# A change to a kernel

A Trainium2 kernel in raw Bass. Each change is traced through the code before it is run; then its result is given, and at the end why.

## The inputs

From the reference program:

~~~python
D_MODEL = 1024
BATCH = 1
SEQ = 512
DEPTH = 2
CHUNK = 64
N_META = 16
EPS = 1e-6
GLA_HEADS = 4
GLA_DV = D_MODEL // 2 // GLA_HEADS
GLA_DK = GLA_DV // 2
GLA_LOWRANK = 16
GLA_TAU = 16.0
FOX_DH = 64
FOX_HEADS = D_MODEL // 2 // FOX_DH
Q_BLOCK = 128
FORGET_BIAS_INIT = 4.0
D_FF = 128 * (-(-8 * D_MODEL // (3 * 128)))
CONV_W = 3
GLA_WIDTH = GLA_HEADS * GLA_DV
FOX_WIDTH = FOX_HEADS * FOX_DH
MIX_WIDTH = GLA_WIDTH + FOX_WIDTH
IN_SIZES = (GLA_HEADS * GLA_DK, GLA_HEADS * GLA_DK, GLA_WIDTH, GLA_WIDTH, GLA_LOWRANK,
            FOX_WIDTH, FOX_WIDTH, FOX_WIDTH, FOX_HEADS)
N_IN = sum(IN_SIZES)
DEPTH_2 = 1
N_HEADS = 8
HEAD_DIM = 128
ATTN_WIDTH = N_HEADS * HEAD_DIM
N_IDX_HEADS = 8
IDX_DIM = 64
TOPK_MAX = 256
CONV_WIDTH = D_MODEL
CONV_K = 3
D_FF_2 = ((8 * D_MODEL // 3 + 255) // 256) * 256
IDX_SCALE = (N_IDX_HEADS ** -0.5) * (IDX_DIM ** -0.5)
PROJ_WIDTH = int(sum(_PROJ_SIZES))
PROJ_SPLITS = [int(s) for s in np.cumsum(_PROJ_SIZES)[:-1]]
def setup_inputs(seed=0):
    out = dict(first_inputs(seed))
    for name, value in second_inputs(seed + 1).items():
        if name != "x":
            out[name + "_2"] = value
    return out
def setup_inputs(seed=0):
    import zlib
    import numpy as np
    out = dict(_drawn_inputs(seed))
    spreads = {}
    factors = {'gla_norm': 3.904, 'norm_mix_g_2': 2.725, 'norm_ffn_g_2': 11.273, 'norm_final_g_2': 8.027}
    for name, (base, spread) in spreads.items():
        noise = np.random.default_rng([zlib.crc32(name.encode()), seed]).standard_normal(out[name].shape)
        drawn = base * np.exp(spread * noise) if base else spread * noise
        out[name] = __import__('jax').numpy.asarray(drawn.astype(out[name].dtype))
    for name, factor in factors.items():
        out[name] = (out[name] * factor).astype(out[name].dtype)
    return out
~~~

## The kernel

This version passes the check below. Parts that the changes do not touch are left out, as marked.

~~~python
from collections import deque
from contextlib import ExitStack
from itertools import zip_longest
import numpy as np
import concourse.bass as bass
from concourse import mybir
F32 = mybir.dt.float32
F32R = mybir.dt.float32r
BF16 = mybir.dt.bfloat16
ALU = mybir.AluOpType
ACT = mybir.ActivationFunctionType
AX = mybir.AxisListType
D = 1024
L = 528
NM = 16
# ... lines 16 to 25 left out
NW = 2
WMAX = 11 * 128
QSCALE = 128 ** -0.5
IDX_SCALE = (8 ** -0.5) * (64 ** -0.5)
# ... lines 30 to 47 stand in the diff
    return out
def tiles():
    out = []
    def fm(role, name, layer, c0, nk=8, k0=0, cols=128):
        out.append(((name, layer, k0, nk, [(c0, cols)]), role))
    def tm(role, name, layer, c0, cols):
        step = 1024 // cols
        for k in range(0, 8, step):
# ... lines 56 to 65 stand in the diff
        gates = ("w_in", l, 0, 8, [(3088, 8), (1536, 16), (None, 8)]), ("ffglr", l)
        if l:
            out.append(gates)
        fm(("gq", l, 0), "w_in", l, 0)
# ... lines 70 to 87 left out
        for half in range(2):
            gated(l, half, ("w_up", l, 0), ("w_up", l, DFF), ("up", l), ((0,), (1,), ("up", l)))
            for j in range(8):
                fm(("down", l, half, j), "w_down", l, 128 * j, nk=11, k0=11 * half)
# ... lines 92 to 114 left out
    for half in range(2):
        gated(2, half, ("w_up_2", 0, 0), ("w_gate_2", 0, 0), ("u2",), ((), (), ("g2",)))
        for j in range(8):
            fm(("d2", half, j), "w_down_2", 0, 128 * j, nk=11, k0=11 * half)
# ... lines 119 to 146 left out
ROLE = [role for _, role in PLAN]
SIZE = [nk * sum(n for _, n in cols) for (_, _, _, nk, cols), _ in PLAN]
WIDE = [sum(n for _, n in cols) for (_, _, _, _, cols), _ in PLAN]
AT = {role: i for i, role in enumerate(ROLE)}
TOKEN_MAJOR = ("gk", "gv", "fv", "vv")
PARTS = {"ki": FULL, "cu": TAPS, "cc": TAPS, "dk": FULL}
REALS = ("qi", "cb", "gb", "yc", "dq", "ga", "ya", "mo", "u2", "g2", "d2")
def parts_of(role):
    if role[0] in REALS or role[:2] == ("down", 1):
        return REAL
    if role[:2] == ("up", 1):
        return TAPS
    return PARTS.get(role[0], FULL)
def places():
    place, was, early, n, first, run = {}, {}, {}, 0, 0, 0
    last, k = [-1] * (NW * WMAX), 0
    for i, role in enumerate(ROLE):
        if role[0] in ("out", "ffglr"):
            continue
        if role[0] == "seven":
            if ROLE[i - 1][0] != "seven":
                first, run = i, 1
                while ROLE[i + run][0] == "seven":
                    run += 1
                k = 0 if n % 2 == 0 else 3
            elif i - first == run // 2:
# ... lines 173 to 177 left out
        size = 512 if role[0] == "seven" else WMAX
        before = max(last[at:at + size])
        if before >= 0:
            was[i] = before
        if ROLE[i - 1][0] == "seven" and role[0] != "seven":
            early[i] = [max(last[at + c:at + min(c + 512, SIZE[i])]) for c in (0, 512, 1024)]
        last[at:at + size] = [i] * size
    return place, was, early
def raw_places():
    at, lay, read, ring, count, n, freed = {}, {}, {}, {}, {}, 0, -1
    last = [-1] * RAW
    for i, role in enumerate(ROLE):
# ... lines 190 to 193 left out
        lay[i] = {c for c in last[n:n + size] if c >= 0}
# ... lines 195 to 197 left out
        last[n:n + size] = [i] * size
        n += size
    return at, lay, read, ring, count
def weight_places():
    entries, at, sums_at, made, ready, size, sums = [], {}, {}, [], {}, 0, 0
    for i, (entry, role) in enumerate(PLAN):
        if role[0] != "seven":
# ... lines 205 to 207 left out
        elif ROLE[i - 1][0] != "seven":
            f, half, first = role[1:4]
            pairs = range(first, 11)
            block = 65536 * len(pairs)
            blocks = {}
            for p in (1, 5, 2, 3):
                blocks[p] = size, False
                for jj in pairs:
                    entries.append(PLAN[AT["seven", f, half, jj, p]][0])
                    if p != 5:
                        at[AT["seven", f, half, jj, p]] = size
                    size += 65536
            own = blocks[5]
            for p, (base, more) in SUMS:
                base = own if p == 7 else blocks[base]
                more = own if p == 5 else blocks[more]
                for of, add in (base, False), (more, True):
                    for q in range(4):
                        made.append((sums + q * block // 4, block // 4, (of[0] + q * block // 4, of[1]), add))
                blocks[p] = sums, True
                for jj in pairs:
                    c = AT["seven", f, half, jj, p]
                    at[c], ready[c] = sums, len(made)
                    sums += 65536
    return entries, at, made, ready, sums
PLACE, WAS, EARLY = places()
RAWAT, RAWLAY, RAWREAD, RING, LOADED = raw_places()
ENTRIES, WEIGHT_AT, MADE, READY, SUMS_SIZE = weight_places()
def schedule():
    steps = []
    state = {"split": 0, "next": 0, "spread": False, "made": 0, "work": 0, "rested": 2, "piece": 0}
    rests, held, todo = [], [], deque()
    done = set()
    def step(*what):
        steps.append(what)
# ... lines 243 to 251 left out
            state["split"] += state["piece"] == 0
        return out
    def background(i):
# ... lines 255 to 261 stand in the diff
        i = state["next"]
        state["next"] += 1
        background(i)
        drain()
# ... lines 266 to 268 left out
        if state["spread"]:
            for pair in zip_longest(later, splits):
                todo.extend(x for x in pair if x)
        else:
            todo.extend(splits + later)
            drain()
        return i
    def drip():
        if todo:
            what = todo.popleft()
            step(*what)
            if what[0] == "rest" and what[2] == REST_PARTS.get(ROLE[what[1]][0], 1) - 1:
                after_rest(what[1])
# ... lines 282 to 284 left out
    def flush():
        drain()
        todo.extend(("rest", i, q) for i in rests for q in range(REST_PARTS.get(ROLE[i][0], 1)))
        rests.clear()
        drain()
    def after_rest(i):
        role = ROLE[i]
        done.add(role)
        if role[0] == "down" and role[2] == 1:
# ... lines 294 to 300 left out
        elif role[0] == "d2" and role[1] == 1:
# ... lines 302 to 316 left out
    def fm(hook=None, at=1, hold=False, before={}, early=()):
        i = take()
        for what in early:
            drip()
            step(*what)
        if early:
            let_go()
        nk = PLAN[i][0][3]
        for k in range(nk):
            if hook and k == at:
                step(*hook)
            if k in before:
                step(*before[k])
            step("mm", i, k, k + 1)
            if k < nk - 1:
                yield
        held.append(i)
        if not hold:
            let_go()
        yield
    def tm(hook=None):
        name = ROLE[state["next"]][0]
# ... lines 339 to 350 left out
    def run(fg, bg=(), rate=lambda: 1.0):
        due, back, alive = 0.0, iter(bg), True
        for _ in fg:
            drip()
            due += rate()
            while alive and due >= 1.0:
                due -= 1.0
                try:
                    if next(back) == "blocked":
                        due = 0.0
                except StopIteration:
                    alive = False
        flush()
        for _ in back:
            pass
# ... lines 366 to 371 stand in the diff
            if ROLE[i - 1][0] != "seven":
                flush()
            state["next"] += 1
# ... lines 375 to 380 stand in the diff
            step({1: "p1st", 2: "c11", 5: "p5th", 6: "u2nd", 7: "c22", 3: "c12", 4: "c21"}[p], f, half, jj)
            if p == 3 and f < 2:
                pieces.append(("conv7", f, half, jj, 1))
            if p == 4:
                pieces.extend([("conv7", f, half, jj, 0)] if f < 2 else [])
                pieces.extend(("%s7" % what, f, half, jj) for what in ("silu", "gate", "hidh", "hidl"))
            yield
        while pieces:
            step(*pieces.popleft())
        yield
    def operands(f):
        halves = [(kind + "7", f, p) for kind, p in (
            ("high", 1), ("high", 2), ("low", 1), ("high", 4), ("low", 2), ("high", 5), ("low", 4), ("high", 6), ("low", 5),
            ("high", 7), ("low", 6), ("high", 3), ("low", 7), ("low", 3))]
        return [dict(enumerate((("norm7", f, j) for j in range(8)), 2)),
# ... lines 396 to 401 stand in the diff
        state["split"] += 1
    def attention(l):
        step("zeros", l)
        state["spread"] = True
        whole = AT["whole", l, 6]
        late = []
        def fg():
            if l:
                first = take()
# ... lines 411 to 414 left out
                yield from fm(before={1: ("ffsel", l), 3: ("evac", first), 5: ("evac", first + 1)})
            else:
                yield from fm(hold=True)
                first = take()
                step("ffp", l)
                step("ffc", l)
                yield from fm(hook=("rms", ("attn", l)), at=6, before={7: ("ffsel", l)}, hold=True)
                held.insert(1, first)
# ... lines 423 to 426 left out
            for _ in range(4):
                yield from fm()
            for role in ("gr", 0), ("gr", 1), ("fk", 2), ("fq", 2), ("gr", 2), ("gr", 3), ("fk", 3), ("fq", 3):
                assert ROLE[state["next"]] == (role[0], l, role[1])
# ... lines 431 to 434 left out
                if role == ("fk", 3):
                    assert ("mix", 1) in done
                    yield from fm(before={2: ("mixin", l, 0), 5: ("mixin", l, 1)})
                elif role == ("fq", 3):
                    late.append(("mixin", l, 4))
                    assert ("mix", 4) in done
                    yield from fm(before={3: ("mixin", l, 2), 6: ("mixin", l, 3)})
# ... lines 442 to 446 left out
            yield from fm(before={1: ("mixin", l, 5)})
            for _ in range(5):
# ... lines 449 to 458 left out
            state["next"] += 1
# ... lines 460 to 464 left out
        def bg():
# ... lines 466 to 501 left out
            for _ in range(3):
                yield
            for w in range(18):
# ... lines 505 to 528 left out
                if i == 3 and w < 16:
                    step("fmeta", l, w)
                    if w == 10:
                        assert ("out of", ("fq", l, 3)) in done
                        for what in late:
                            step(*what)
# ... lines 535 to 560 left out
        for j in range(6):
            i = state["next"]
            state["next"] += 1
# ... lines 564 to 574 left out
    def ffn_conv(l):
        step("pads", l)
        def fg():
            for half in range(2):
                if half:
                    yield from seven()
                else:
                    yield from fm(hold=True, before={k: ("add", ("ffn", l), k) for k in range(1, 8)})
                    yield from fm(hook=("rms", ("ffn", l)), at=5)
                    for _ in range(20):
                        yield from fm()
                made = [] if half else operands(l)
                for j in range(8):
                    yield from fm(before=made[j] if j < len(made) else {})
# ... lines 589 to 591 left out
    def index_and_conv():
        step("idxpads")
        state["spread"] = True
        def fg():
            yield from fm(hook=("rmsmid",), at=7, hold=True)
            yield from fm(early=[("midln",), ("midexp",)], before={4: ("rmsend",)})
            for j in range(1, 4):
                yield from fm(before={3: ("iw",)} if j == 2 else {})
            for _ in range(24):
# ... lines 601 to 606 left out
            for _ in range(16):
                yield from fm()
        base = state["next"]
        def bg():
            while ("qi", 3) not in done or state["next"] < base + 6:
# ... lines 612 to 625 left out
    def heads():
        state["spread"] = True
        def fg():
# ... lines 629 to 635 left out
            for _ in range(8 - GATES, 8):
# ... lines 637 to 659 left out
    def plain(n):
        def fg():
            for _ in range(n):
                yield from fm()
        run(fg())
# ... lines 665 to 680 stand in the diff
        i = take()
        for k in range(11):
            step("mmhalf", i, 0, k)
        step("last", 0)
# ... lines 685 to 690 left out
        step("last", 1)
# ... lines 692 to 719 left out
    def mix():
        for _ in range(16):
# ... lines 722 to 763 left out
SQ_ADD = square_adds()
def banks():
    out, g = {}, 0
    for i, role in enumerate(ROLE):
        if role[0] == "seven":
            first = AT[role[:4] + (1,)]
            if i == first:
                out[i], g = g, 1 - g
            else:
                out[i] = out[first]
# ... lines 774 to 778 left out
        if role[0] not in TOKEN_MAJOR:
# ... lines 780 to 785 left out
SUMS_IN = count_of(("norm7", "sum7"))
def tapped():
    out = {}
    for what in STEPS:
        if what[0] == "rest" and ROLE[what[1]][0] == "up":
            _, l, half, jj, which = ROLE[what[1]]
            out[nth7(l, half, jj), which] = len(out) + 1
        elif what[0] == "conv7":
            out[nth7(*what[1:4]), what[4]] = len(out) + 1
    return out
def first_of_stage(role):
    return (role[0] == "ki" or (role[0] == "gq" and role[2] == 0) or role[:1] + role[2:] in (("part", 0), ("whole", 6))
            or (role[0] == "up" and role[2:] == (0, 0, 0)) or (role[0] in ("down", "d2") and role[-1] == 0)
            or (role[0] in ("yc", "ya", "mo") and role[1] == 0) or role == ("u2", 0, 0))
# ... lines 800 to 813 left out
def flat(ap):
    return ap.rearrange("p a b -> p (a b)")
def hid_nth(role):
    if role[0] in ("up", "down"):
# ... lines 818 to 825 left out
class Signals:
    def __init__(self, nc, ctx):
# ... lines 828 to 834 left out
        self.chunk = new("chunk")
# ... lines 836 to 861 left out
        self.sums_dve, self.seven_in, self.seven_lo = new("sums_dve"), new("seven_in"), new("seven_lo")
        self.mid_sum = new("mid_sum")
        self.last, self.sq_half = new("last"), new("sq_half")
        self.k_lo, self.q_lo = new("k_lo"), new("q_lo")
        self.la, self.kd, self.state, self.mix_gla, self.gated_mix = new("la"), new("kd"), new("state"), new("mix_gla"), new("gated_mix")
# ... lines 867 to 873 left out
        self.final_pool, self.made = new("final_pool"), new("made")
        self.consts, self.pool, self.sel, self.meta_pool = new("consts"), new("pool"), new("sel"), new("meta_pool")
        self.kzero, self.idxzero, self.vzero = new("kzero"), new("idxzero"), new("vzero")
OWN, LYING = {1: 0, 2: 1, 5: 2, 6: 3}, {7: 0, 4: 1, 3: 2, 8: 3}
class Memory:
    def __init__(self, nc, ctx, nvec):
        def sb(name, shape, dt=F32, c=ctx):
            return c.enter_context(nc.sbuf_tensor(name, shape, dt))
        self.hT = sb("hT", [128, 8, L])
        self.aH = sb("aH", [128, 8, L], F32R)
        with ExitStack() as c1:
            low = sb("low", [128, 8 * L], F32, c1)
# ... lines 886 to 897 left out
        self.after = sb("after", [128, 128])
# ... lines 899 to 909 left out
        with ExitStack() as c:
# ... lines 911 to 913 left out
            with ExitStack() as c1:
# ... lines 915 to 923 left out
            with ExitStack() as c1:
# ... lines 925 to 928 left out
            self.gt = flat(self.gk[:, :, :])[:, 0:2 * L].rearrange("p (a t) -> p a t", a=2)
            self.gate = self.S[:, :, :, :].rearrange("p a b c -> p (a b c)")[:, 0:4 * L].rearrange("p (a t) -> p a t", a=4)
            with ExitStack() as cg:
                self.la = sb("la", [128, 5, 256], F32, cg)
                self.gv = sb("gv", [128, 5, 512], F32, cg)
            with ExitStack() as cf:
                self.negc = sb("negc", [128, 4, L], F32, cf)
                with ExitStack() as cw:
# ... lines 937 to 942 left out
        with ExitStack() as c:
            self.hidH = sb("hidH", [128, 11, L], F32R, c)
            with ExitStack() as c1:
# ... lines 946 to 949 left out
            with ExitStack() as c1:
                source1 = sb("source1", [128, 8 * 4 * 264], F32, c1)
            seven1 = sb("seven1", [128, 8 * 4 * 264], F32R, c)
        with ExitStack() as c:
            with ExitStack() as c1:
# ... lines 955 to 957 left out
            with ExitStack() as c1:
# ... lines 959 to 964 left out
            with ExitStack() as c1:
# ... lines 966 to 973 left out
            with ExitStack() as c1:
# ... lines 975 to 980 left out
                self.sm2 = sb("sm2", [128, 8, 8], F32, c1)
                self.Sb2 = [self.tmpn[:, 0, :], self.tmpn[:, 2, :]]
            with ExitStack() as c1:
                self.mH = sb("m2H", [128, 8, 512], F32R, c1)
# ... lines 985 to 990 stand in the diff
            self.Gt = sb("G2", [128, 2, 512], F32, c)
            with ExitStack() as c1:
# ... lines 993 to 998 stand in the diff
    def high(self, i):
        return self.wH[:, PLACE[i]:PLACE[i] + SIZE[i]] if i in PLACE else self.woH[:, ROLE[i][2], :]
    def low(self, i):
        return self.wL[:, PLACE[i]:PLACE[i] + SIZE[i]] if i in PLACE else self.woL[:, ROLE[i][2], :]
    def raw(self, i):
# ... lines 1004 to 1010 stand in the diff
        return t.rearrange("p (k t) -> p k t", k=4)
    def seven_operand(self, f, p):
        n = STAGE[f][1]
        if p in LYING:
            both = [flat(t[:, :, :])[:, 1056 * LYING[p]:1056 * LYING[p] + 4 * n] for t in (self.aH, self.aL)]
# ... lines 1016 to 1034 left out
def pe_program(nc, m, s):
# ... lines 1036 to 1038 left out
    def operand(role, k):
        if role[0] in ("part", "whole") and k < 4:
# ... lines 1041 to 1043 left out
        if role[0] in ("down",):
            return m.hidH, m.hidL, 0
        if role[0] == "d2":
# ... lines 1047 to 1052 left out
    def wait_operand(role, k):
# ... lines 1054 to 1060 left out
        elif role[0] == "up":
            e.wait_ge(s.a_lo, OPERAND["prep", ("ffn", role[1]), k])
        elif role[0] == "u2":
# ... lines 1064 to 1068 left out
        elif role[0] in ("down", "d2"):
# ... lines 1070 to 1081 left out
    def mm(i, ka, kb):
        role, g, parts = ROLE[i], BANK[i], parts_of(ROLE[i])
        nk, k0, w = PLAN[i][0][3], PLAN[i][0][2], WIDE[i]
        if role[0] in ("down", "d2"):
            k0 = 0
        M = min(w, 128)
        wh = m.high(i)[:, 0:nk * w].rearrange("p (k n) -> p k n", n=w)
        wl = m.low(i)[:, 0:nk * w].rearrange("p (k n) -> p k n", n=w)
        if ka == 0:
# ... lines 1091 to 1096 left out
            if token_major[g]:
                n, first = token_major[g]
                e.wait_ge(s.tm_act, 2 * n - (1 if first else 0))
                e.wait_ge(s.tm_dve, 2 * n - (1 if first else 0))
# ... lines 1101 to 1112 left out
        if kb == nk:
            done.then_inc(s.chunk, 1)
    def prod7(f, half, jj, p):
        i, key = AT["seven", f, half, jj, p], (f, half, jj)
# ... lines 1117 to 1127 left out
            e.wait_ge(s.sums_act, SUMS_ACT[("p1st",) + key])
        elif p == 7:
            e.wait_ge(s.sums_act, SUMS_ACT[("u2nd",) + key])
        elif p == 3:
# ... lines 1132 to 1138 stand in the diff
        wl = m.low(i).rearrange("p (k n) -> p k n", n=128)
        xh, xl = m.seven_operand(f, p)
        for k in range(4):
            for c, (a, b) in enumerate(((wh, xh), (wh, xl), (wl, xh))):
                done = e.matmul(out, a[:, k, :], b[:, k, :], start=(p in (1, 2, 5) and k == 0 and c == 0),
                                stop=(k == 3 and c == 2), skip_group_check=p not in (1, 2, 5))
        done.then_inc(s.chunk, 1)
    def mmhalf(i, half, k):
        role, g = ROLE[i], BANK[i]
        wh = m.high(i)[:, 0:1408].rearrange("p (k n) -> p k n", n=128)
        wl = m.low(i)[:, 0:1408].rearrange("p (k n) -> p k n", n=128)
# ... lines 1150 to 1157 left out
        if k == 10:
            done.then_inc(s.chunk, 1)
# ... lines 1160 to 1163 left out
    def tm(i, j):
        role = ROLE[i]
# ... lines 1166 to 1187 left out
        wh = m.high(i)[:, 0:1024].rearrange("p (k n) -> p k n", n=cols)
        wl = m.low(i)[:, 0:1024].rearrange("p (k n) -> p k n", n=cols)
# ... lines 1190 to 1212 left out
        if j == 4:
            done.then_inc(s.chunk, 1)
        elif k == 7 and j:
            done.then_inc(s.tm_mm, 1)
    def ffp(l):
        i = AT["ffglr", l]
# ... lines 1219 to 1222 left out
        for k in range(0, 8, 4):
            for q in range(4):
                if l == 0:
                    e.wait_ge(s.x[k + q], 16)
                else:
                    e.wait_ge(s.psum, NTH["evac", AT["down", 0, 1, k + q]])
# ... lines 1229 to 1232 left out
        done.then_inc(s.chunk, 1)
    def ffsel(l):
        i = AT["ffglr", l]
# ... lines 1236 to 1253 left out
    def rtok(key):
# ... lines 1255 to 1259 left out
        for j, (t0, _) in enumerate(TOK):
# ... lines 1261 to 1263 left out
    def gz(l, bk):
        if bk == 0:
            e.wait_ge(s.psum, NTH["evac", AT["gq", l, 1]])
# ... lines 1267 to 1377 left out
    def fo(l, w):
# ... lines 1379 to 1392 left out
        for q, (j, t, at, nq, first, last) in enumerate(tiles):
            for hh in range(2):
                c = 128 * p + 64 * hh
                done = e.matmul(X[64 * hh:64 * hh + 64, 3, at:at + nq], m.fv[:, j, c:c + 64],
                                m.PT[:, 2 * (n % 2) + hh, t, 0:nq], start=first, stop=last)
# ... lines 1398 to 1405 left out
    def iw():
        e.wait_ge(s.psum, NTH["evac", AT["ki",]])
# ... lines 1408 to 1472 left out
    for _ in range(WARM):
# ... lines 1474 to 1479 left out
    for kind, *args in STEPS:
        if kind in parts:
            parts[kind](*args)
def act_program(nc, m, s, XT):
# ... lines 1484 to 1492 left out
    def split(i, q, parts):
# ... lines 1494 to 1496 left out
        if i in EARLY:
            e.wait_ge(s.chunk, EARLY[i][q] + 1)
            if q == 0:
                e.wait_ge(s.ring[RING[i]], 16 * LOADED[i])
        elif q == 0:
            e.wait_ge(s.ring[RING[i]], 16 * LOADED[i])
            if i in WAS:
                e.wait_ge(s.chunk, WAS[i] + 1)
            elif i not in PLACE:
                e.wait_ge(s.fo, 32 * (ROLE[i][1] + 1))
        e.activation(m.high(i)[:, c], m.raw(i)[:, c], ACT.Copy).then_inc(s.w_hi, 1)
    def operand_high(out, h, g):
        e.activation(out, h, ACT.Copy, scale=g).then_inc(s.a_hi, 1)
    def prep(key, j):
# ... lines 1511 to 1514 left out
        elif key == ("attn", 1):
            e.wait_ge(s.psum, NTH["evac", AT["down", 0, 1, j]])
        elif key[0] == "ffn":
            e.wait_ge(s.psum, NTH["evac", AT["out" if j < 6 else "whole", key[1], j]])
            if j >= 6:
                e.wait_ge(s.chunk, AT["out", key[1], 5] + 1)
        elif key == ("ffn2",):
            e.wait_ge(s.psum, NTH["evac", AT["mo", j]])
        t0 = NM if key == ("ffn2",) else 0
        operand_high(m.aH[:, j, t0:L], m.hT[:, j, t0:L], m.vc(key if len(key) == 2 else "ffn2", j))
    def sq(key, j):
        t0 = NM if key in (("ffn2",), ("final",)) else 0
        if key == ("final",):
            e.wait_ge(s.psum, NTH["evac", AT["d2", 1, j]])
# ... lines 1529 to 1546 left out
    def ffc(l):
        i = AT["ffglr", l]
        e.wait_ge(s.chunk, i + 1)
# ... lines 1550 to 1559 left out
    def last(half):
# ... lines 1561 to 1563 left out
        e.wait_ge(s.last, half + 1)
# ... lines 1565 to 1573 left out
    def prepmid(j):
        if j == 0:
            e.wait_ge(s.meta2, 16)
        e.wait_ge(s.psum, NTH["evac", AT["down", 1, 1, j]])
# ... lines 1578 to 1606 left out
    def tmout(i, j):
        if j % 2:
            return
        role, w = ROLE[i], WIDE[i]
# ... lines 1611 to 1622 left out
        if j == 4:
            e.wait_ge(s.chunk, i + 1)
# ... lines 1625 to 1628 left out
    def rest(i, q):
        role = ROLE[i]
# ... lines 1631 to 1657 left out
        elif role[0] == "up":
            _, l, half, jj, which = role
# ... lines 1660 to 1667 left out
            if which:
# ... lines 1669 to 1671 left out
                if half and jj == 0:
                    e.wait_ge(s.chunk, AT["down", l, 0, 7] + 1)
# ... lines 1674 to 1713 left out
        elif role[0] == "g2":
            _, half, jj = role
# ... lines 1716 to 1718 left out
            e.activation(m.Gt[:, b, :], m.Gt[:, b, :], ACT.Silu).then_inc(s.gate, 1)
            if half and jj == 0:
                e.wait_ge(s.chunk, AT["d2", 0, 7] + 1)
            e.wait_ge(s.gated, n + 1)
# ... lines 1723 to 1728 stand in the diff
        e.wait_ge(s.chunk, i + 1)
        if f == 2:
            if nth >= 2:
                e.wait_ge(s.gated, nth - 1)
# ... lines 1733 to 1735 left out
    def p5th(f, half, jj):
        i, n, nth = AT["seven", f, half, jj, 5], STAGE[f][1], nth7(f, half, jj)
        e.wait_ge(s.chunk, i + 1)
# ... lines 1739 to 1743 left out
    def u2nd(f, half, jj):
        i, n = AT["seven", f, half, jj, 6], STAGE[f][1]
        e.wait_ge(s.chunk, i + 1)
        e.activation(m.pair_out(f, jj, 1)[:, 0:n], m.G[BANK[i]][:, 0, 0:n], ACT.Copy).then_inc(s.sums_act, 1)
    def c21(f, half, jj):
        i, n = AT["seven", f, half, jj, 4], STAGE[f][1]
        e.wait_ge(s.chunk, i + 1)
# ... lines 1751 to 1773 left out
    def hidh7(f, half, jj):
        high, low, product = hid_tile(m, f, jj)
        if half and jj == 0:
            e.wait_ge(s.chunk, AT[("d2", 0, 7) if f == 2 else ("down", f, 0, 7)] + 1)
        e.wait_ge(s.gated, nth7(f, half, jj) + 1)
        e.activation(high, product, ACT.Copy).then_inc(s.hid_hi, 1)
    def evac(i):
        role = ROLE[i]
        if role[0] == "ya":
            j = role[1]
            if j == 0:
                e.wait_ge(s.psum, NTH["evac", AT["ga", 7]])
            table["set"] = "other"
            e.activation(m.sga[:, j, :], m.sga[:, j, :], ACT.Sigmoid).then_inc(s.sig_a, 1)
    def mixin(l, k):
# ... lines 1789 to 1796 left out
        if k == 4:
            e.wait_ge(s.chunk, AT["fq", l, 3] + 1)
        operand_high(mix_tile(m, k)[0], m.mixT[:, k, :], 1.0)
    def attin(h):
# ... lines 1801 to 1803 left out
        if h == 2:
            e.wait_ge(s.chunk, AT["ga", 7] + 1)
# ... lines 1806 to 1826 left out
    def gdec(l):
        e.wait_ge(s.gdec, l + 1)
        lnexp()
        e.activation(flat(m.dec[:, :, :]), X[:, 2, 0:16], ACT.Exp, scale=1.0 / 16).then_inc(s.gdec_exp, 1)
# ... lines 1831 to 1855 left out
    def ft(l, w, r):
# ... lines 1857 to 1861 left out
        if r < 2:
            nt = 3 if i == 1 else min(i + 1, 4)
            e.activation(flat(m.PT[:, b + r, 0:nt, :]), X[:, 2, 0:128 * nt], ACT.Copy).then_inc(s.f_pt, 1)
# ... lines 1865 to 1905 left out
    def dt(n):
# ... lines 1907 to 1910 left out
        e.activation(flat(m.PT2[:, n % 2, 0:nt, :]), X[:, 2, 0:128 * nt], ACT.Copy).then_inc(s.d_pt, 1)
# ... lines 1912 to 1924 left out
    parts = {"high7": high7, "p1st": p1st, "p5th": p5th, "u2nd": u2nd, "c21": c21, "conv7": conv7, "silu7": silu7, "hidh7": hidh7, "split": split, "prep": prep, "xm": xm, "gains": gains, "ffc": ffc, "sq": sq, "rms": rms, "prepmid": prepmid, "last": last, "rmshalf": rmshalf, "rmsmid": rmsmid, "rmsend": rmsend, "midln": midln, "midexp": midexp,
# ... lines 1926 to 1928 left out
    for kind, *args in STEPS:
        if kind in parts:
            parts[kind](*args)
# ... lines 1932 to 1935 left out
def mix_tile(m, k):
    high, low = (m.mixH, m.mixL) if k < 2 else (m.mixH2, m.mixL2) if k < 4 else (m.aH, m.aL)
    kx = k - 2 if 2 <= k < 4 else k
    return high[:, kx, :], low[:, kx, :]
# ... lines 1940 to 1949 left out
def dve_program(nc, m, s):
# ... lines 1951 to 1954 left out
    def split(i, q, parts):
        c = piece(i, q, parts)
        if ROLE[i][0] == "ffglr":
            l = ROLE[i][1]
            e.wait_ge(s.ring[RING[i]], 16 * LOADED[i])
            if l:
                e.wait_ge(s.chunk, AT["ffglr", 0] + 1)
# ... lines 1962 to 1968 left out
        e.tensor_tensor(m.low(i)[:, c], m.raw(i)[:, c], m.high(i)[:, c].bitcast(F32), ALU.subtract).then_inc(s.w_lo, 1)
    def gains():
        e.wait_ge(s.vecs, 16)
        e.tensor_tensor(m.gains[:, :], m.vc("final", 0, 8), m.vc("mix2", 0, 8), ALU.mult).then_inc(*own.one())
        for f in range(2):
            for t in range(3 if f in SEVEN else 0):
                w = m.vc(("cw", f, t), NFF + SEVEN[f], NFF - SEVEN[f])
                e.tensor_scalar(w, w, -1.0, None, ALU.mult).then_inc(*own.one())
    def operand_low(step, out, h, g, high):
        e.wait_ge(s.a_hi, OPERAND[step])
        e.scalar_tensor_tensor(out=out, in0=h, scalar=g, in1=high.bitcast(F32), op0=ALU.mult,
# ... lines 1980 to 2005 left out
    def mixin(l, k):
        e.wait_ge(s.a_hi, OPERAND["mixin", l, k])
        high, low = mix_tile(m, k)
        e.tensor_tensor(low, m.mixT[:, k, :], high.bitcast(F32), ALU.subtract).then_inc(s.a_lo, 1)
    def attin(h):
        e.wait_ge(s.a_hi, OPERAND["attin", h])
        high, low = (m.q2H[:, h, :], m.attL[:, h, :]) if h < 2 else (m.aH[:, h, NM:L], m.aL[:, h, NM:L])
        e.tensor_tensor(low, m.attnT[:, h, :], high.bitcast(F32), ALU.subtract).then_inc(s.a_lo, 1)
# ... lines 2014 to 2022 left out
    def add(key, j):
        squares = m.squares if key[0] == "ffn" else m.mixT
        to, by = ((0, 1), (2, 3), (4, 5), (6, 7), (0, 2), (4, 6), (0, 4))[j - 1]
        first = SQ_ADD[key, 1]
        if j < 5:
            e.wait_ge(s.square, max(NTH["sq", key, 0], NTH["sq", key, 2 * j - 1]))
        else:
            e.wait_ge(s.sq_dve, first - 1 + (2, 4, 6)[j - 5])
# ... lines 2031 to 2048 left out
    def tmout(i, j):
        role, n, w = ROLE[i], TM_NTH[ROLE[i][:-1]], WIDE[i]
        if j == 0:
# ... lines 2052 to 2056 left out
            first = 2 if w == 512 else 1
            e.scalar_tensor_tensor(out=out[:, 0:256], in0=X[0:16, 3, 0:256], scalar=r, in1=meta_part(m, first), op0=ALU.mult,
# ... lines 2059 to 2079 left out
    def evac(i):
        role = ROLE[i]
        if role[0] != "ffglr":
            e.wait_ge(s.chunk, i + 1)
# ... lines 2084 to 2098 left out
        elif role[0] == "gr":
            l, h = role[1:]
            if h < 2:
                e.wait_ge(s.go, 8 * l + 8)
            else:
                e.wait_ge(s.gated_mix, 4 * l + h - 1)
# ... lines 2105 to 2112 stand in the diff
            _, l, half, jj, which = role
            if role[2:] == (0, 0, 0):
                e.wait_ge(s.rms, RMS["rms", ("ffn", l)])
            scaled(i, m.Hs[:, 2 * (jj % 2) + which, 2 + parts_of(role)[0][1]:L + 2]).then_inc(s.psum, 1)
# ... lines 2117 to 2149 left out
        elif role[0] == "u2":
# ... lines 2151 to 2153 left out
        elif role[0] == "g2":
            scaled(i, m.Gt[:, role[2] % 2, :]).then_inc(s.psum, 1)
    def rest(i, q):
        role = ROLE[i]
# ... lines 2158 to 2178 left out
        elif role[0] == "up":
            _, l, half, jj, which = role
# ... lines 2181 to 2247 left out
        elif role[0] == "g2":
            _, half, jj = role
            n, b = hid_nth(role) + jj, jj % 2
            e.wait_ge(s.gate, n + 1)
            e.tensor_tensor(m.Gt[:, b, :], m.Gt[:, b, :], m.U[:, b, :], ALU.mult).then_inc(s.gated, 1)
            e.wait_ge(s.hid_hi, n + 1)
            e.tensor_tensor(m.hid2L[:, jj, :], m.Gt[:, b, :], m.hid2H[:, jj, :].bitcast(F32),
                            ALU.subtract).then_inc(s.hid_lo, 1)
# ... lines 2256 to 2262 stand in the diff
                                          scalar=m.vc("ffn2" if f == 2 else ("ffn", f), j),
                                          in1=m.rbc[:, t + n * half:t + n * half + n], op0=ALU.mult, op1=ALU.mult)
        done.then_inc(s.seven_in, 1)
    def sum7(f, p):
        out = m.seven_source(f, p)
        e.wait_ge(s.seven_in, SUMS_IN["sum7", f, p] - 1)
        if p in (5, 7):
            e.tensor_tensor(out, m.seven_source(f, 4 if p == 5 else 1), m.seven_source(f, 8), ALU.subtract).then_inc(s.seven_in, 1)
        else:
            e.scalar_tensor_tensor(out=out, in0=m.seven_source(f, 5 if p == 6 else 6), scalar=-1.0,
                                   in1=m.seven_source(f, 1 if p == 6 else 2), op0=ALU.mult,
                                   op1=ALU.subtract).then_inc(s.seven_in, 1)
    def low7(f, p):
        high, low = m.seven_operand(f, p)
        e.wait_ge(s.seven_hi, NTH["high7", f, p])
        e.wait_ge(s.seven_in, SUMS_IN["sum7", f, 3])
        e.tensor_tensor(low, m.seven_source(f, p), high.bitcast(F32), ALU.subtract).then_inc(s.seven_lo, 1)
    def c11(f, half, jj):
        i, n = AT["seven", f, half, jj, 2], STAGE[f][1]
        out = m.pair_out(f, jj, 0)[:, 0:n]
        e.wait_ge(s.sums_act, SUMS_ACT["p1st", f, half, jj])
        e.wait_ge(s.chunk, i + 1)
        e.tensor_tensor(out, out, X[:, 2 + BANK[i], 0:n], ALU.add).then_inc(s.sums_dve, 1)
    def c22(f, half, jj):
        i, n = AT["seven", f, half, jj, 7], STAGE[f][1]
        out = m.pair_out(f, jj, 1)[:, n:2 * n]
        e.wait_ge(s.sums_act, SUMS_ACT["p5th", f, half, jj])
        e.wait_ge(s.chunk, i + 1)
        e.tensor_tensor(out, out, m.G[BANK[i]][:, 0, 0:n], ALU.add).then_inc(s.sums_dve, 1)
    def c12(f, half, jj):
        i, n = AT["seven", f, half, jj, 3], STAGE[f][1]
        out = m.pair_out(f, jj, 1)[:, 0:n]
        e.wait_ge(s.sums_act, SUMS_ACT["u2nd", f, half, jj])
        e.wait_ge(s.chunk, i + 1)
# ... lines 2297 to 2316 left out
    def hidl7(f, half, jj):
        high, low, product = hid_tile(m, f, jj)
        e.wait_ge(s.hid_hi, nth7(f, half, jj) + 1)
        e.tensor_tensor(low, product, high.bitcast(F32), ALU.subtract).then_inc(s.hid_lo, 1)
# ... lines 2321 to 2325 left out
    def last(half):
        i = len(PLAN) - 1
        c = slice(NM + 256 * half, NM + 256 * half + 256)
        e.wait_ge(s.chunk, i + 1 + half)
        e.tensor_tensor(m.hT[:, 7, c], m.G[BANK[i]][:, half, 0:256], m.hT[:, 7, c], ALU.add).then_inc(s.last, 1)
# ... lines 2331 to 2342 left out
    def pads(l):
        e.wait_ge(s.chunk, AT["out", l, 5] + 1)
        e.memset(m.Hs[:, :, 0:2], 0.0).then_inc(*own.one())
    def gz(l, bk):
# ... lines 2347 to 2351 left out
        e.scalar_tensor_tensor(out=flat(m.la[0:mt, js[0]:js[0] + len(js), :]), in0=X[0:mt, bk, 0:w], scalar=0.0, in1=tv,
                               op0=ALU.min, op1=ALU.subtract).then_inc(s.la, 1)
    def gb(l, bk):
# ... lines 2355 to 2358 left out
        kv = flat(m.gk[0:mt, js[0]:js[0] + len(js), :])
# ... lines 2360 to 2393 left out
    def fsum(l):
        e1, e2 = m.mixT[0:8, 6, :], m.mixT[0:8, 7, :]
        e.wait_ge(s.psum, NTH["evac", AT["ffglr", l]])
# ... lines 2397 to 2450 left out
    def iw():
        e.wait_ge(s.iw, 1)
        e.tensor_scalar(flat(m.wtok[:, :, :]), X[:, 2, 0:32], IDX_SCALE, None, ALU.mult).then_inc(s.wtok, 1)
# ... lines 2454 to 2512 left out
    parts = {"norm7": norm7, "sum7": sum7, "low7": low7, "c11": c11, "c22": c22, "c12": c12, "conv7": conv7, "gate7": gate7,
             "hidl7": hidl7, "split": split, "gains": gains, "prep": prep, "prepmid": prepmid, "mixin": mixin, "attin": attin, "sq": sq, "add": add,
             "rmsmid": rmsmid, "midln": midln, "rtok": rtok, "tmout": tmout, "evac": evac, "rest": rest, "normed": normed, "last": last, "store": store,
             "pads": pads, "gz": gz, "gb": gb, "gst": gst, "gn": gn, "fsum": fsum, "fs": fs, "fmeta": fmeta, "fn": fn, "ftail": ftail,
             "iw": iw, "is": iscore, "itri": itri, "top": top, "mask": mask, "dt": dt, "ds": ds, "dn": dn}
    for kind, *args in STEPS:
        if kind in parts:
            parts[kind](*args)
def pool_program(nc, m, s, CS, W, SU):
    e = nc.gpsimd
    own = Tally(s.pool)
    before = [own.sem, 0]
    def ordered():
        if before[1]:
            e.wait_ge(before[0], before[1])
    def constant(t, first, base=None, value=None, op=None):
        ordered()
        e.memset(t, first).then_inc(*own.one())
        before[:] = [own.sem, own.n]
        if op is not None:
# ... lines 2533 to 2535 left out
            before[:] = [own.sem, own.n]
    def xm(l, j):
        if l == 0:
# ... lines 2539 to 2543 left out
            before[:] = [s.meta_pool, j + 1]
    def store(half, j):
# ... lines 2546 to 2551 left out
        before[:] = [own.sem, own.n]
# ... lines 2553 to 2556 left out
        before[:] = [s.final_pool, 2 * half + BY_POOL.index(j) + 1]
    def zeros(l):
        if l:
            e.wait_ge(s.chunk, AT["down", l - 1, 1, 7] + 1)
# ... lines 2561 to 2563 left out
        before[:] = [s.kzero, l + 1]
    def make(n):
        to, size, (at, of_sums), add = MADE[n]
        out = SU[to:to + size].rearrange("(p n) -> p n", p=128)
        block = (SU if of_sums else W)[at:at + size].rearrange("(p n) -> p n", p=128)
        if n:
            e.wait_ge(s.made, 16 * n)
        if add:
            e.dma_start(out, block, accum_op=ALU.add, max_dma_last_dim=8192).then_inc(s.made, 16)
        else:
            e.dma_start(out, block).then_inc(s.made, 16)
# ... lines 2575 to 2587 left out
    def idxpads():
        e.wait_ge(s.chunk, AT["down", 1, 1, 7] + 1)
# ... lines 2590 to 2623 left out
    before[:] = [own.sem, own.n]
    for t in range(4):
        for c, n, row in (0, 8, 0), (32, 16, 8):
# ... lines 2627 to 2632 left out
            else:
                done.then_inc(*own.one())
                before[:] = [own.sem, own.n]
    parts = {"make": make, "xm": xm, "store": store, "zeros": zeros, "fsum": fsum, "sums": sums, "idxpads": idxpads, "rtok": rtok}
    for kind, *args in STEPS:
        if kind in parts:
            parts[kind](*args)
def sp_program(nc, m, s, W, XT, MT, VE, WAU, OUT, SU):
    e = nc.sync
    def load(i):
# ... lines 2643 to 2646 left out
        if i in READY:
            e.wait_ge(s.made, 16 * READY[i])
# ... lines 2649 to 2653 left out
    def meta2():
        e.wait_ge(s.seven_in, SUMS_IN["norm7", 1, 7])
# ... lines 2656 to 2680 left out
        if kind in parts:
# ... lines 2682 to 2729 left out
def kernel(**inputs):
# ... lines 2731 to 2737 left out
    sums = nc.dram_tensor("sums", (2, 8, L), F32, kind="Internal").ap()
# ... lines 2739 to 2741 left out
~~~

## The check

Each version is built for the chip and then run in the instruction-level simulator with its race detector on. The run must end, and the outputs must be finite and agree with the reference within bounds. A version can fail by a data race, a semaphore race, a deadlock, NaN or inf, wrong values, a read of memory that it has not written, or a refusal by the build. The simulator fills memory that was never written with NaN and refuses most reads of bytes that still belong to an earlier tile.

## Change 1, to the kernel above

~~~diff
--- before.py
+++ after.py
@@ -30,18 +30,18 @@
 TOPK = 132
 GATES = 3
 WARM = 16
-SEVEN = {0: 11, 1: 11, 2: 11}
+SEVEN = {0: 11, 1: 11, 2: 4}
 STAGE = {0: (0, 264), 1: (12, 258), 2: (16, 256)}
 RAW, LEAST, LOADS = 4 * 1408, 512, 11
 SUMS = (5, (1, 5)), (6, (5, 3)), (4, (6, 2)), (7, (5, 3))
-EVERY = (1.5, 2.5, 3.0)
+EVERY = (1.4, 2.5, 2.3, 2.3)
 RATE_STATE, RATE_OUT, RATE_FOX, RATE_INDEX, RATE_HEADS = 0.5, 0.75, 0.8, 0.33, 0.62
 LNEXP = "natural_log_exp_and_others"
-def by_seven(pairs):
-    out = [(0, 1), (0, 2), (0, 5)] if pairs else []
-    for jj in range(pairs - 1):
+def by_seven(first):
+    out = [(first, 1), (first, 2), (first, 5)] if first < 11 else []
+    for jj in range(first, 10):
         nx = jj + 1
-        if nx < pairs - 1:
+        if nx < 10:
             out += [(jj, 6), (nx, 1), (jj, 7), (nx, 2), (nx, 5), (jj, 3), (jj, 4)]
         else:
             out += [(jj, 6), (nx, 1), (jj, 7), (nx, 2), (nx, 5), (jj, 3), (nx, 6), (jj, 4), (nx, 7), (nx, 3), (nx, 4)]
@@ -56,10 +56,10 @@
             out.append(((name, layer, k, step, [(c0, cols)]), role + (k // step,)))
     def gated(f, half, u, g, pair, extra):
         name, layer, c0 = u
-        for jj in range(0 if half else 11):
+        for jj in range(0 if half else SEVEN[f]):
             fm(pair + (half, jj) + extra[0], name, layer, c0 + 128 * (11 * half + jj))
             fm(extra[2] + (half, jj) + extra[1], g[0], g[1], g[2] + 128 * (11 * half + jj))
-        for jj, p in by_seven(11 * half):
+        for jj, p in by_seven(0 if half else SEVEN[f]):
             of, k0 = {1: (u, 0), 2: (u, 4), 5: (g, 0), 6: (g, 4), 7: (g, 0), 4: (u, 4), 3: (g, 4)}[p]
             fm(("seven", f, half, jj, p), of[0], of[1], of[2] + 128 * (11 * half + jj), nk=4, k0=k0)
     for l in range(2):
@@ -255,7 +255,7 @@
         n = state["made"]
         state["work"] += 0.25 if ROLE[i][0] == "seven" else 1
         if n < len(MADE) and state["work"] >= state["rested"] and ROLE[i][0] not in ("part", "whole"):
-            state["rested"] = max(state["work"], state["rested"]) + EVERY[3 * n // len(MADE)]
+            state["rested"] = max(state["work"] - 1, state["rested"]) + EVERY[n // 32]
             step("make", n)
             state["made"] += 1
     def take():
@@ -366,6 +366,9 @@
         state["spread"] = False
     pieces = deque()
     def seven():
+        last = deque()
+        if ROLE[state["next"]][1:3] == (2, 0):
+            last.extend(last_operands(2))
         while ROLE[state["next"]][0] == "seven":
             i = state["next"]
             _, f, half, jj, p = ROLE[i]
@@ -375,6 +378,9 @@
             background(i)
             for what in splits_at(i):
                 step(*what)
+            if last:
+                for what in last.popleft():
+                    step(*what)
             if pieces:
                 step(*pieces.popleft())
             step("prod7", f, half, jj, p)
@@ -396,6 +402,14 @@
                 dict(zip((2, 4, 6, 8), (("sum7", f, p) for p in (5, 6, 7, 3)))),
                 dict(zip((1, 3, 4, 6, 8), halves[0:5])), dict(zip((1, 3, 5, 7, 9), halves[5:10])),
                 dict(zip((1, 3, 5, 7), halves[10:]))]
+    def early_operands():
+        n, c = [("norm7", 2, j) for j in range(8)], [("sum7", 2, p) for p in (5, 6, 7, 3)]
+        h, w = [("high7", 2, p) for p in (1, 2, 5, 6)], [("low7", 2, p) for p in (1, 2, 5)]
+        return [{2: n[0], 4: n[1], 6: n[2]}, {2: n[3], 4: n[4], 6: n[5]}, {1: n[6], 3: n[7], 6: c[0]},
+                {1: c[1], 2: h[0], 5: w[0], 6: h[1]}, {1: c[2], 4: w[1], 5: h[2]}, {1: c[3], 4: w[2], 5: h[3]}]
+    def last_operands(f):
+        return [[(kind + "7", f, p) for kind, p in group] for group in (
+            (("low", 6), ("high", 7)), (("high", 3),), (("low", 7),), (("high", 4),), (("low", 3),), (("low", 4),))]
     def short_split():
         assert ROLE[state["split"]][0] == "out"
         step("split", state["split"], 0, 1)
@@ -665,16 +679,14 @@
     def ffn_gate():
         def fg():
             for half in range(2):
-                if half:
-                    yield from seven()
-                else:
+                if not half:
                     yield from fm(hold=True)
                     yield from fm(hook=("rms", ("ffn2",)))
-                    for _ in range(20):
-                        yield from fm()
-                made = [] if half else operands(2)
+                    for made in early_operands():
+                        yield from fm(before=made)
+                yield from seven()
                 for j in range(8 - half):
-                    yield from fm(before=made[j] if j < len(made) else {})
+                    yield from fm()
         run(fg())
         final()
     def final():
@@ -985,6 +997,8 @@
                 sb("between", [128, 1408], F32, c1)
                 self.mL = sb("m2L", [128, 8, 512], F32R, c1)
         with ExitStack() as c:
+            with ExitStack() as c1:
+                scratch = [sb("scratch0", [128, 11, 512], F32, c1), sb("scratch1", [128, 11, 512], F32, c1)]
             self.hid2H = sb("hid2H", [128, 11, 512], F32R, c)
             self.hid2L = sb("hid2L", [128, 11, 512], F32R, c)
             self.U = sb("U2", [128, 2, 512], F32, c)
@@ -993,6 +1007,7 @@
                 source2 = sb("source2", [128, 8 * 4 * 256], F32, c1)
             seven2 = sb("seven2", [128, 8 * 4 * 256], F32R, c)
         self.seven_own, self.source_own, self.source_low = (seven1, seven2), (source1, source2), low
+        self.scratch = [flat(t[:, 7:11, :]) for t in scratch]
     def vc(self, key, j=0, n=1):
         c = VEC[key] + j
         return self.vec[:, c:c + n]
@@ -1004,7 +1019,9 @@
         return self.raw_all[:, RAWAT[i]:RAWAT[i] + SIZE[i]]
     def seven_source(self, f, p):
         n = STAGE[f][1]
-        if p in LYING:
+        if p in LYING and f == 2:
+            t = self.scratch[LYING[p] % 2][:, 1024 * (LYING[p] // 2):1024 * (LYING[p] // 2) + 1024]
+        elif p in LYING:
             t = self.source_low[:, 1056 * LYING[p]:1056 * LYING[p] + 4 * n]
         else:
             t = self.source_own[f // 2][:, 4 * n * (2 * OWN[p] + 1):4 * n * (2 * OWN[p] + 2)]
@@ -1132,7 +1149,7 @@
             e.wait_ge(s.sums_act, SUMS_ACT[("p5th",) + key])
         elif p == 4:
             e.wait_ge(s.sums_dve, SUMS_DVE[("c22",) + key])
-        if jj == 0:
+        if (half, jj) == ((0, SEVEN[2]) if f == 2 else (1, 0)):
             e.wait_ge(s.seven_lo, NTH["low7", f, p])
         e.wait_ge(s.w_lo, SPLIT_DONE[i][0])
         wh = m.high(i).rearrange("p (k n) -> p k n", n=128)
@@ -1723,6 +1740,8 @@
             e.activation(m.hid2H[:, jj, :], m.Gt[:, b, :], ACT.Copy).then_inc(s.hid_hi, 1)
     def high7(f, p):
         e.wait_ge(s.seven_in, SUMS_IN["norm7", f, 7] if p in (1, 2, 4) else SUMS_IN["sum7", f, p])
+        if f == 2 and p in LYING:
+            e.wait_ge(s.chunk, AT["g2", 0, SEVEN[2] - 1] + 1)
         e.activation(m.seven_operand(f, p)[0], m.seven_source(f, p), ACT.Copy).then_inc(s.seven_hi, 1)
     def p1st(f, half, jj):
         i, n, nth = AT["seven", f, half, jj, 1], STAGE[f][1], nth7(f, half, jj)
@@ -2105,8 +2124,8 @@
             scaled(i, m.gate[:, h % 2, :]).then_inc(s.psum, 1)
         elif role[0] in ("part", "whole", "out", "down", "mo", "d2"):
             parts = parts_of(role)
-            if role[0] in ("down", "d2") and role[-2] == 0:
-                e.wait_ge(s.seven_in, SUMS_IN["norm7", 2 if role[0] == "d2" else role[1], role[-1]])
+            if role[0] == "down" and role[-2] == 0:
+                e.wait_ge(s.seven_in, SUMS_IN["norm7", role[1], role[-1]])
             h = split_view(m.hT[:, role[-1], parts[0][1]:L], parts)
             e.tensor_tensor(h, m.psum(i), h, ALU.add).then_inc(s.psum, 1)
         elif role[0] == "up":
@@ -2256,7 +2275,7 @@
     def norm7(f, j):
         t, n = STAGE[f]
         if j == 0:
-            e.wait_ge(s.chunk, AT["g2", 0, 10] + 1 if f == 2 else AT["up", f, 0, 10, 1] + 1)
+            e.wait_ge(s.chunk, AT["u2", 0, 0] + 1 if f == 2 else AT["up", f, 0, 10, 1] + 1)
         for half in range(2):
             p = ((1, 2), (8, 4))[half][j // 4]
             done = e.scalar_tensor_tensor(out=m.seven_source(f, p)[:, j % 4, :], in0=m.hT[:, j, t + n * half:t + n * half + n],
~~~

### Trace

Step 1. The hunks, in order.
- `SEVEN[2]` goes 11 → 4. `EVERY` gets four entries. `by_seven` takes the first pair instead of a pair count.
- `gated` issues plain pairs `range(SEVEN[f])` in half 0, then the seven-product roles from `SEVEN[f]`.
- `background` indexes `EVERY[n // 32]`.
- `seven()` pops `last_operands(2)` groups when the run is (2, 0).
- `early_operands` and `last_operands` are new orders of `norm7`, `sum7`, `high7`, `low7`.
- `ffn_gate` uses them and runs `seven()` in both halves.
- `Memory` adds `scratch0`/`scratch1` at the addresses of `hid2H`/`hid2L`. `seven_source` uses rows 7 to 10 of them for f = 2.
- `prod7` moves its `seven_lo` wait. `high7` gains a `chunk` wait. The `d2` evacuation loses a `seven_in` wait. `norm7` for f = 2 waits on `u2 0 0`.

Step 2. Plan. `by_seven(11)` gives `[]`, since `first < 11` fails and `range(11, 10)` is empty, and `by_seven(0)` gives the old 11-pair order. `by_seven(4)` starts (4,1),(4,2),(4,5),(4,6),(5,1),(4,7),(5,2),(5,5),(4,3),(4,4). At jj = 9 the tail covers pairs 9 and 10. Pairs 4 to 10 each get seven products, so the roles agree with `pairs = range(first, 11)`.

Step 3. Sums in DRAM. Each run of sevens makes 4 sums × 2 sources × 4 quarters = 32 entries of `MADE`. Four runs give 128, so `n // 32` stays in 0 to 3. For seven pairs `block // 4` is 114688 elements, or 896 per partition over 128 partitions. The index closes.

Step 4. Scratch layout. `flat(t[:, 7:11, :])` has 2048 elements. `LYING` 7→0, 4→1, 3→2, 8→3 places p = 7 in scratch0 [0,1024), p = 4 in scratch1 [0,1024), p = 3 in scratch0 [1024,2048) and p = 8 in scratch1 [1024,2048). The four are disjoint. Plain pairs 0 to 3 write `hid2H`/`hid2L` rows 0 to 3, which are not rows 7 to 10. Row 7 is first written by `hidh7` for jj = 7, which waits on `gated`. That follows products whose first uses waited for `seven_lo`.

Step 5. Could `high7` for p = 7, 4, 3 overwrite `aH` while plain products still read it? `seven_operand` puts these at `1056 * LYING[p]` in `aH` and `aL`. The new line `e.wait_ge(s.chunk, AT["g2", 0, SEVEN[2] - 1] + 1)` holds ScalarE until the last plain chunk. `low7` waits for `high7` through `seven_hi`, so `aL` is covered as well.

Step 6. The schedule of the six plain blocks after `u2 0 0` and `g2 0 0`, from `early_operands`:
- block 0: norm7 0, 1, 2; block 1: norm7 3, 4, 5;
- block 2: norm7 6, norm7 7, sum7 5;
- block 3: k = 1 sum7 6, k = 2 high7 1, k = 5 **low7 1**, k = 6 high7 2;
- block 4: k = 1 sum7 7, k = 4 low7 2, k = 5 high7 5;
- block 5: k = 1 sum7 3, k = 4 low7 5, k = 5 high7 6.

`fm` emits `step(*before[k])` in exactly this order, and `dve_program` walks `STEPS` in order. On VectorE's queue low7 1 therefore stands before sum7 7 and sum7 3.

Step 7. Is low7 1 able to start there? Its body is unchanged:
`e.wait_ge(s.seven_hi, NTH["high7", f, p])`
`e.wait_ge(s.seven_in, SUMS_IN["sum7", f, 3])`.
`SUMS_IN = count_of(("norm7", "sum7"))` is by its name and uses a running count of those steps. `sum7` agrees with that, waiting for its own count minus one. The body of `count_of` is left out. Each `norm7` and each `sum7` increments `seven_in` once. Stages 0 and 1 contribute 12 each, 24 in all. In stage 2, sum7 3 is the twelfth, so its count is 36.

Step 8. The value of `seven_in` at low7 1: 24 + 8 norms + sum7 5 + sum7 6 = 34. The wait asks for 36. The two missing increments come from sum7 7 and sum7 3, both VectorE instructions queued behind this wait. The Trainium skill's page on PSUM states that the VectorE queue is strict FIFO, so the later sums cannot pass it. Every printed increment of `seven_in` is in `norm7` or `sum7`, both on VectorE, so no other engine supplies the two counts.

Step 9. Does the old order avoid this? In `operands`, the first dictionary holds all eight `norm7`, the second all four `sum7`, and the `low7` steps start in the third. The wait on sum7 3 was then always behind its producer. Stages 0 and 1 still use `operands` and get past it. Only stage 2 now places `low7` ahead of the sums.

Step 10. The wait does have a purpose. For own products the low part lies over the source: `source2` and `seven2` share an address, and sum7 7 reads `seven_source(f, 1)`. With low7 1 first, sum7 7 would take an overwritten operand. The order in `early_operands` is thus unsuited to the data as well, but the wait acts first.

Step 11. Consequences. VectorE stops in block 3, so later `u2`/`g2` evacuations and low parts never run. TensorE then lacks freed banks, or at the latest stops at `e.wait_ge(s.seven_lo, NTH["low7", f, p])` in `prod7` for (0, 4). ScalarE stops at high7 5, 6 or beyond.

Step 12. Remaining places. The `last_operands` groups run at products 0 to 5: low7 6 and high7 7, high7 3, low7 7, high7 4, low7 3, low7 4. Product p = 7 comes at index 5, p = 3 at 8 and p = 4 at 9, each after its low part. The half-1 products reuse the same operands, which `d2` half 0 does not write. The dropped `d2` wait had guarded `hT` against in-place adds before `norm7` read it. Both are VectorE instructions, and all stage-2 norms now precede (0, 4) in the order, with products that depend on them. These close.

Step 13. Weighing. The certain fault is VectorE waiting at low7 1 for 36 while it holds 34, with the missing increments behind it on the same in-order queue. It does not depend on timing. The possible value fault of step 10 lies behind it and is never reached. The forecast is a deadlock in the last feed-forward stage.

Verdict before the run: it deadlocks (chance of passing: 4 in 100).

### Result

The version deadlocked.

~~~text
DeadlockException: Deadlock detected!
simulate(): machine quiescent with 15 timeline(s) still parked — deadlock:
  Core 0: DVE waits for an instruction of its own.
  Core 0: DVE is stuck at I-26003 (TensorTensor, kernel.py:2298): seven_in (Sem208) is 34 and must be >= 36. DVE I-26013 (TensorTensor, kernel.py:2289) would add 1, but comes 5 instructions after this wait, on the same engine; 1 more
~~~

## Trying a fix

Step 8 found this fault: the stuck I-26003 is low7 1, with seven_in (Sem208) at 34 of 36; I-26013 is sum7 7, and the cut end likely means sum7 3. Step 10 rules out a weaker wait, so both sums must move ahead of low7 1.

~~~diff
--- before.py
+++ after.py
@@ -407,5 +407,5 @@
         h, w = [("high7", 2, p) for p in (1, 2, 5, 6)], [("low7", 2, p) for p in (1, 2, 5)]
         return [{2: n[0], 4: n[1], 6: n[2]}, {2: n[3], 4: n[4], 6: n[5]}, {1: n[6], 3: n[7], 6: c[0]},
-                {1: c[1], 2: h[0], 5: w[0], 6: h[1]}, {1: c[2], 4: w[1], 5: h[2]}, {1: c[3], 4: w[2], 5: h[3]}]
+                {1: c[1], 2: h[0], 5: c[2], 6: h[1]}, {1: c[3], 4: w[0], 5: h[2]}, {1: w[1], 4: w[2], 5: h[3]}]
     def last_operands(f):
         return [[(kind + "7", f, p) for kind, p in group] for group in (
~~~

All four sums now precede every low part on VectorE, so seven_in can reach 36 and no source is overwritten before its last sum. Each low7 still follows its high7, and the running counts follow the new order. The risk is what the deadlock hid: the first seven-product run in half 0, its bank waits and weight loads in left-out lines, and the new order of the DRAM sums. These look consistent where printed. Chance of passing: 77 in 100.

The patched version passed the check.

The run confirms that the moved sums end the deadlock and that the values agree; the patched version was not run on a chip. The patch cures the fault: every wait stays. It gives up only the early places of low7 1 and low7 2, now at k = 4 of the fifth block and k = 1 of the sixth. The forecast's "no source is overwritten before its last sum" rests on the left-out end of `seven_operand`. Its "Step 10 rules out a weaker wait" holds only as far as sum7 7, which reads `seven_source(f, 1)`: sum7 3 reads the sources of 6 and 2, so step 10 does not rule out a wait of low7 1 for sum7 7 alone, and sum7 3 had to move ahead of low7 1 only because the patch keeps the wait for 36.

## Why change 1 failed

The deciding rule is the Trainium skill's PSUM page: the VectorE queue is strict FIFO, so a wait there cannot be met by an instruction behind it. A chip would therefore hang too. Before the change, the dictionaries of `operands` put all four sums ahead of any `low7`, so the same wait could be met.

The trace in hindsight. The forecast was right, with the right cause. Steps 6 to 8 decided it. The message confirms the two counts of step 8 and so the running count that step 7 took from the name `count_of`.

Step 11 is false in "ScalarE stops at high7 5, 6 or beyond": ScalarE stops ahead of high7 5, at the latest in `rest` of `g2 0 2`, which waits on `psum` for an evacuation queued behind low7 1 on VectorE. The waits of high7 5 and 6 in `high7` ask for 33 and 34, and `seven_in` is 34, so neither would hold ScalarE. Among the `high7` steps, high7 7, asking for 35, is the first whose wait would.

Step 10's overlap of low part and source rests on the left-out end of `seven_operand`; its overwrite was not run. The patched version does not have that order, since sum7 7 and sum7 3 precede low7 1.

To carry over. When steps of one in-order engine are re-spread over a schedule, compute each wait's target count and check that every increment it needs from that same engine is emitted earlier; here a wait for the last sum was placed before two of the sums.
